# # Cross-partition maximum for the output scale moved from GpSimd to TensorE, with load reordering at the phase boundaries

A Trainium2 kernel in Tile, reviewed for correctness before it was run.

## The reference

~~~python
import jax, jax.numpy as jnp
from jax import lax
import numpy as np
D_MODEL = 1024
BATCH = 1
SEQ = 2048
DEPTH = 1
DEC_BATCH = 1
DEC_SEQ = 2048
PAST_LEN = 128
HEAD_DIM = 64
N_HEADS = 8
N_KV_HEADS = 2
Q_PER_KV = N_HEADS // N_KV_HEADS
ATTN_WIDTH = N_HEADS * HEAD_DIM
KV_WIDTH = N_KV_HEADS * HEAD_DIM
N_FGROUPS = 8
FGROUP_DIM = 64
F_WIDTH = N_FGROUPS * FGROUP_DIM
MIX_WIDTH = ATTN_WIDTH + F_WIDTH
IN_WIDTH = ATTN_WIDTH + 2 * KV_WIDTH + ATTN_WIDTH + F_WIDTH + F_WIDTH
PLE_DIM = 256
GRID_W = 64
Q_BLOCK = 128
ROPE_THETA = 10000.0
EPS = 1e-6
kernel_name = "hybrid_gqa_fnet_encoder"
def _rmsnorm(x, g):
    xf = x.astype(jnp.float32)
    xf = xf * lax.rsqrt(jnp.mean(xf * xf, axis=-1, keepdims=True) + EPS)
    return (xf * g.astype(jnp.float32)).astype(x.dtype)
def _axial_rope_tables(seq_len, dtype):
    rows = seq_len // GRID_W
    row = jnp.repeat(jnp.arange(rows, dtype=jnp.float32), GRID_W)
    col = jnp.tile(jnp.arange(GRID_W, dtype=jnp.float32), rows)
    half = HEAD_DIM // 2
    n_freq = half // 2
    inv_freq = ROPE_THETA ** (-jnp.arange(n_freq, dtype=jnp.float32) / n_freq)
    ang_r = row[:, None] * inv_freq[None, :]
    ang_c = col[:, None] * inv_freq[None, :]
    ang = jnp.concatenate([ang_r, ang_r, ang_c, ang_c], axis=-1)
    return jnp.cos(ang).astype(dtype), jnp.sin(ang).astype(dtype)
def _apply_axial_rope(x, cos, sin):
    x1, x2, x3, x4 = jnp.split(x, 4, axis=-1)
    rot = jnp.concatenate([-x2, x1, -x4, x3], axis=-1)
    return x * cos[None, :, None, :] + rot * sin[None, :, None, :]
def _blocked_gqa(q, k, v):
    B, S, _, _ = q.shape
    n_blk = S // Q_BLOCK
    scale = HEAD_DIM ** -0.5
    qb = q.reshape(B, n_blk, Q_BLOCK, N_KV_HEADS, Q_PER_KV, HEAD_DIM).transpose(1, 0, 3, 4, 2, 5)
    def one_block(qblk):
        s = jnp.einsum('bkgqd,bskd->bkgqs', qblk, k).astype(jnp.float32) * scale
        pr = jax.nn.softmax(s, axis=-1).astype(v.dtype)
        return jnp.einsum('bkgqs,bskd->bqkgd', pr, v)
    o = lax.map(one_block, qb)
    return o.transpose(1, 0, 2, 3, 4, 5).reshape(B, S, ATTN_WIDTH)
def _fourier_branch(f, w_fmix):
    B, S, _ = f.shape
    fg = f.reshape(B, S, N_FGROUPS, FGROUP_DIM).astype(jnp.float32)
    ff = jnp.real(jnp.fft.fft2(fg, axes=(1, 3), norm="ortho")).astype(f.dtype)
    fm = jnp.einsum('bsgc,gcd->bsgd', ff, w_fmix)
    return fm.reshape(B, S, F_WIDTH)
def _layer(h, p, g_norm, w_in, g_q, g_k, w_fmix, w_out, g_ple, w_ple_gate, w_ple):
    B, S, _ = h.shape
    u = _rmsnorm(h, g_norm)
    z = u @ w_in
    cuts = np.cumsum([ATTN_WIDTH, KV_WIDTH, KV_WIDTH, ATTN_WIDTH, F_WIDTH])
    q, k, v, ga, f, gf = jnp.split(z, [int(c) for c in cuts], axis=-1)
    q = q.reshape(B, S, N_HEADS, HEAD_DIM)
    k = k.reshape(B, S, N_KV_HEADS, HEAD_DIM)
    v = v.reshape(B, S, N_KV_HEADS, HEAD_DIM)
    cos, sin = _axial_rope_tables(S, h.dtype)
    q = _apply_axial_rope(_rmsnorm(q, g_q), cos, sin)
    k = _apply_axial_rope(_rmsnorm(k, g_k), cos, sin)
    a = _blocked_gqa(q, k, v) * jax.nn.silu(ga)
    fo = _fourier_branch(f, w_fmix) * jax.nn.silu(gf)
    h = h + jnp.concatenate([a, fo], axis=-1) @ w_out
    gate = jax.nn.sigmoid(_rmsnorm(h, g_ple) @ w_ple_gate)
    return h + (p @ w_ple) * gate
def _trunk(x, p, g_norm, w_in, g_q, g_k, w_fmix, w_out, g_ple, w_ple_gate, w_ple, g_final):
    h = x
    for i in range(DEPTH):
        h = _layer(h, p[i], g_norm[i], w_in[i], g_q[i], g_k[i], w_fmix[i], w_out[i],
                   g_ple[i], w_ple_gate[i], w_ple[i])
    return _rmsnorm(h, g_final)
def setup_inputs(seed: int = 0) -> dict:
    key = jax.random.key(seed)
    ks = jax.random.split(key, 16)
    f32 = jnp.float32
    nrm = lambda k, shape, s: jax.random.normal(k, shape, f32) * s
    return {
        "x_prompt": nrm(ks[0], (BATCH, SEQ, D_MODEL), 1.0),
        "x_sample": nrm(ks[1], (DEC_BATCH, DEC_SEQ, D_MODEL), 1.0),
        "p_prompt": nrm(ks[2], (DEPTH, BATCH, SEQ, PLE_DIM), 1.0),
        "p_sample": nrm(ks[3], (DEPTH, DEC_BATCH, DEC_SEQ, PLE_DIM), 1.0),
        "g_norm": 1.0 + nrm(ks[4], (DEPTH, D_MODEL), 0.02),
        "w_in": nrm(ks[5], (DEPTH, D_MODEL, IN_WIDTH), D_MODEL ** -0.5),
        "g_q": 1.0 + nrm(ks[6], (DEPTH, HEAD_DIM), 0.02),
        "g_k": 1.0 + nrm(ks[7], (DEPTH, HEAD_DIM), 0.02),
        "w_fmix": nrm(ks[8], (DEPTH, N_FGROUPS, FGROUP_DIM, FGROUP_DIM), FGROUP_DIM ** -0.5),
        "w_out": nrm(ks[9], (DEPTH, MIX_WIDTH, D_MODEL), MIX_WIDTH ** -0.5),
        "g_ple": 1.0 + nrm(ks[10], (DEPTH, D_MODEL), 0.02),
        "w_ple_gate": nrm(ks[11], (DEPTH, D_MODEL, D_MODEL), D_MODEL ** -0.5),
        "w_ple": nrm(ks[12], (DEPTH, PLE_DIM, D_MODEL), PLE_DIM ** -0.5),
        "g_final": 1.0 + nrm(ks[13], (D_MODEL,), 0.02),
    }
def reference(x_prompt, x_sample, p_prompt, p_sample, g_norm, w_in, g_q, g_k, w_fmix, w_out,
              g_ple, w_ple_gate, w_ple, g_final):
    y_prompt = _trunk(x_prompt, p_prompt, g_norm, w_in, g_q, g_k, w_fmix, w_out,
                      g_ple, w_ple_gate, w_ple, g_final)
    y_sample = _trunk(x_sample, p_sample, g_norm, w_in, g_q, g_k, w_fmix, w_out,
                      g_ple, w_ple_gate, w_ple, g_final)
    return (y_prompt, y_sample)
_drawn_inputs = setup_inputs
def setup_inputs(seed=0):
    import zlib
    import numpy as np
    out = dict(_drawn_inputs(seed))
    spreads = {}
    factors = {'g_norm': 7.738,
     'g_q': 8.0,
     'g_k': 8.0,
     'g_ple': 64.0,
     'g_final': 7.503,
     'p_prompt': 2.987,
     'p_sample': 2.979,
     'w_ple_gate': 4.461,
     'w_ple': 2.982}
    for name, (base, spread) in spreads.items():
        noise = np.random.default_rng([zlib.crc32(name.encode()), seed]).standard_normal(out[name].shape)
        drawn = base * np.exp(spread * noise) if base else spread * noise
        out[name] = __import__('jax').numpy.asarray(drawn.astype(out[name].dtype))
    for name, factor in factors.items():
        out[name] = (out[name] * factor).astype(out[name].dtype)
    return out
~~~

## The kernel before

This version passed the check below.

Parts that the change does not touch are left out, as marked.

~~~python
import math
from contextlib import ExitStack
import numpy as np
import concourse.bass as bass
import concourse.tile as tile
import concourse.bass_isa as bass_isa
from concourse import mybir
F32 = mybir.dt.float32
F16 = mybir.dt.float16
I32 = mybir.dt.int32
AF = mybir.ActivationFunctionType
ALU = mybir.AluOpType
AX = mybir.AxisListType
PSUM = bass.MemoryType.PSUM
SEQ = 2048
DM = 1024
NT = 16
HD = 64
EPS = 1e-6
U_SC = 2.0 ** 8
W_EXP = 14
QK_EXP = 9
V_SC = 2.0 ** -18
K_ONE = 2.0 ** 12
CAP = 5.0
FILL = 755.0
AHEAD = 13
PVG = 4
NBF = 5
NW = 16
AH = 2
FP = 2
RATE = 1.15
FIRST, SLOW = 30, 0.85
LAG = 3
P32 = 7
O4 = 6
MB = 2
PAD = 6
_E = mybir.EngineType
ALL = {_E.PE, _E.Activation, _E.DVE, _E.Pool, _E.SP}
# ... lines 42 to 55 left out
def shape_constants():
# ... lines 57 to 60 left out
    col = np.tile(np.arange(64, dtype=f), 32)
# ... lines 62 to 76 left out
    def spectrum(g, tok):
        re, im = np.zeros(128), np.zeros(128)
        m = tok % 128
        conj = m > 64
        mm = 128 - m if conj else m
        i, slot = (0, 1) if mm == 64 else (groups[g].index(mm), 0)
        for t in range(NT):
            back = t > 8
# ... lines 85 to 87 left out
            re[(2 * i + slot) * 16 + t], im[(2 * i + slot) * 16 + t] = w.real, w.imag
            if mm not in (0, 64):
                w = w * (-1j if conj != back else 1j)
                re[(2 * i + 1) * 16 + t], im[(2 * i + 1) * 16 + t] = w.real, w.imag
# ... lines 92 to 106 left out
    m12 = np.concatenate([m12, m12], -1)
    ident = np.eye(128)
    return dict(
        c_rope=np.ascontiguousarray(rope),
        c_dft1=c1.astype(f),
        c_dft2=c2.reshape(8, 128, 256).astype(f),
        c_dft2x=c2x.astype(f),
        c_m12=np.ascontiguousarray(m12.astype(f)),
        c_ident=ident.astype(f),
    )
class Build:
    def __init__(self, ctx, tc, a, y):
        self.ctx, self.tc, self.nc = ctx, tc, tc.nc
        self.a, self.y = a, y
        nc = self.nc
        ep = ctx.enter_context
        self.const = ep(tc.tile_pool(name="const", bufs=1))
        self.st = ep(tc.tile_pool(name="st", bufs=2))
        self.psF = ep(tc.tile_pool(name="psF", bufs=3, space=PSUM))
        self.psX, self.nx = None, 0
        self.dq, self.d1, self.nflush, self.bg = None, [], 0, iter(())
        self.slow, self.passed, self.step = [], set(), 0
        self.ahead = iter(())
        self.nw2k = 10
        self.sc = {}
        d = lambda n, s, t: nc.dram_tensor(n, s, t, kind="Internal").ap()
        self.qTd = [d(f"qTd{s}", (NT, 128, 8, 128), F16) for s in range(2)]
        self.kTd = [d(f"kTd{s}", (2, 128, NT // 2, 3, 128), F16) for s in range(2)]
        self.vd = [d(f"vd{s}", (2, 128, NT, 64), F32) for s in range(2)]
        self.gd = [d(f"gd{s}", (128, NT, 512), F32) for s in range(2)]
        self.gfd = [d(f"gfd{s}", (NT, 128, 512), F32) for s in range(2)]
        self.fod = [d(f"fod{s}", (NT, 128, 512), F32) for s in range(2)]
        self.agd = [d(f"agd{s}", (2, 512, SEQ), F32) for s in range(2)]
        self.bdd = d("bdd", (128, 2, 4, 128), F32)
        self.wd = {}
    def bank(self):
        self.nx += 1
        if self.psX is not None and self.nx % 8 < 5:
            return self.psX.tile([128, 512], F32, name="ps_x")
        return self.psF.tile([128, 512], F32, name="ps_f")
    def defer(self, fn, first=False):
        if self.dq is None:
            fn()
            return [-1]
        tk = [None]
        def go():
            fn()
            tk[0] = self.nflush
        (self.d1 if first else self.dq).append(go)
        return tk
    def defer_slow(self, fn):
# ... lines 158 to 161 left out
        def go():
            fn()
            tk[0] = self.nflush - 1
        self.slow.append(go)
        return tk
    def run_slow(self, n):
# ... lines 168 to 173 left out
    def flush(self):
        self.flush1()
        q, self.dq = self.dq, []
        for fn in q:
            fn()
        self.nflush += 1
    def after(self, ticket, more=0):
        while self.dq is not None and (ticket[0] is None or self.nflush <= ticket[0] + more):
            yield None
    def keep(self, name, shape, dt=F32):
        return self.const.tile(shape, dt, name=name, tag=name)
    def rsqrt(self, x, n, u="", e=None, st=None):
        st = st or self.st
        e = e or self.nc.vector
        tl = lambda m: st.tile([128, n], F32, name=f"rs{u}{n}_{m}", tag=f"rs{u}{n}_{m}", bufs=2)
# ... lines 189 to 207 left out
    def pow2(self, name, m, exp):
        nc, st = self.nc, self.st
        mm = st.tile([128, 1], F32, name="p2_mm")
        nc.gpsimd.partition_all_reduce(mm[:], m, 128, bass_isa.ReduceOp.max)
        return self.pow2_all(name, mm, exp)
    def pow2_all(self, name, mm, exp):
        nc, st = self.nc, self.st
        p = st.tile([128, 1], F32, name="p2_p")
# ... lines 216 to 232 left out
    def weights(self, blocks, stage, ahead):
# ... lines 234 to 243 left out
        for b, (name, src, cols, g, dest) in enumerate(blocks):
            mx = st.tile([128, 8], F32, name="w_mx")
# ... lines 246 to 249 left out
            if g is not None:
                m2 = st.tile([128, 8], F32, name="w_m2")
                nc.vector.tensor_tensor(out=m2[:], in0=mx[:], in1=g[:], op=ALU.mult)
                mx = m2
            m1 = st.tile([128, 1], F32, name="w_m1")
            nc.vector.tensor_reduce(out=m1[:], in_=mx[:], op=ALU.max, axis=AX.X, apply_absolute_value=True)
            mm = st.tile([128, 1], F32, name="p2_mm")
# ... lines 257 to 260 left out
            if g is not None:
                gs = st.tile([128, 8], F32, name="w_gs")
# ... lines 263 to 274 left out
    def weight_far(self, name, src, cols, g, pool):
        nc, st = self.nc, self.st
        sl, ahead, nk = {}, AH, src.shape[0] // 128
        def load(j):
            if j < 2 * nk:
                sl[j] = pool.tile([128, 512], F32, name="w_st", tag="w2k", bufs=self.nw2k)
# ... lines 281 to 284 left out
        mx = st.tile([128, 8], F32, name="w_mx")
# ... lines 286 to 291 left out
        def scale():
            m = mx
            if g is not None:
                m = st.tile([128, 8], F32, name="w_m2")
                nc.vector.tensor_tensor(out=m[:], in0=mx[:], in1=g[:], op=ALU.mult)
            m1 = st.tile([128, 1], F32, name="w_m1")
# ... lines 298 to 300 left out
            if g is not None:
                gs = st.tile([128, 8], F32, name="w_gs")
# ... lines 303 to 305 left out
        self.wd[name] = nc.dram_tensor("wd_" + name, (128, 2, nk, cols), F16, kind="Internal").ap()
        for _ in range(3):
            yield
        for k in range(nk):
            load(k + nk + ahead)
            w = sl.pop(k + nk)
            o = pool.tile([128, 2, 512], F16, name="w_o", tag="w2k", bufs=self.nw2k)
# ... lines 313 to 319 left out
    def embed_rows(self, pool):
        nc, st = self.nc, self.st
        src = [self.a[n].rearrange("a o (t r) d -> r (a o t) d", t=NT) for n in ("p_prompt", "p_sample")]
        self.ptd = nc.dram_tensor("ptd", (2 * NT, 128, 4, 128), F16, kind="Internal").ap()
        self.pb = self.keep("pb", [128, 2 * NT])
        tl = {}
        def load(i):
            if i < NT:
                tl[i] = pool.tile([128, 2, 256], F32, name="p_in", tag="w2k", bufs=self.nw2k)
# ... lines 329 to 334 left out
        for i in range(NT):
# ... lines 336 to 341 left out
            f = st.tile([128, 2], F32, name="p_f")
# ... lines 343 to 345 left out
            hl = pool.tile([128, 2, 2, 256], F16, name="p_hl", tag="w2k", bufs=self.nw2k)
# ... lines 347 to 352 left out
            pT = pool.tile([128, 2, 4, 128], F16, name="p_T", tag="w2k", bufs=self.nw2k)
# ... lines 354 to 357 left out
    def transpose_hl(self, hl, out):
        self.nc.sync.dma_start_transpose(out.rearrange("p b k r -> p (b k) r"), hl[:].rearrange("p b c -> p (b c)"))
    def mm(self, ps, lhs, rhs, n=512, ks=8):
        i = 0
        for k in range(ks):
# ... lines 363 to 368 left out
    def load_dft1x(self, pool, dma):
        self.dft1x = pool.tile([128, 2, 128], F32, name="dft1x", bufs=1)
        for i in range(2):
            dma(self.dft1x[:, i], self.a["c_dft1"][i])
    def setup(self, tmp):
# ... lines 374 to 382 left out
        for n in ("g_q", "g_k"):
            self.gb[n] = tmp.tile([128, 64], F32, name="b_" + n)
            nc.gpsimd.dma_start(self.gb[n][:], a[n].to_broadcast([128, 64]))
        self.dft1 = tmp.tile([128, 128], F32, name="dft1", bufs=1)
# ... lines 387 to 389 left out
    def setup2(self, tmp):
        nc, a, st = self.nc, self.a, self.st
        self.gqk = []
        for n in ("g_q", "g_k"):
            gb = self.gb[n]
            m = st.tile([128, 1], F32, name="g_m")
# ... lines 396 to 399 left out
            t = tmp.tile([128, 128], F32, name=n + "_t")
# ... lines 401 to 406 left out
    def channel_map(self, pool):
        nc, a = self.nc, self.a
        tl = lambda n, *s: pool.tile(list(s), F32, name=n, tag="w2k", bufs=self.nw2k)
# ... lines 410 to 459 left out
    def project(self, P, PU, W, early, wkv, wq, wga, bg, mid):
        nc, st = self.nc, self.st
        CH, NC = 2, NT // 2
# ... lines 463 to 470 left out
        def load_rope(i):
            c = steps[i][1]
            RT[i] = P.tile([128, 2, CH, 128], F32, name="rt", bufs=2)
# ... lines 474 to 478 left out
        def load_x(i, tt):
                s, c = steps[i]
                x = PU.tile([128, DM], F32, name="x", bufs=5)
                nc.sync.dma_start(x[:], self.xrow(s, c * CH + tt))
                X.setdefault(i, []).append(x)
        def sq_u(i):
            SU[i] = st.tile([128, CH], F32, name="n_su", bufs=3)
            for tt in range(CH):
                j = P.tile([128, 2 * DM], F16, name="jk", tag="sq", bufs=1)
                nc.scalar.activation(j[:, :DM], X[i][tt][:], AF.Square, accum_out=SU[i][:, tt:tt + 1])
        def square_z(i):
            sq = P.tile([128, CH, 10, 64], F32, name="sq", tag="sq", bufs=1)
            nc.scalar.activation(sq[:], Z[i][0][:], AF.Square)
            return sq
        def newton(iq, iu, sq):
            ms = P.tile([128, 11 * CH], F32, name="n_ms", bufs=2)
            q, u = ms[:, :10 * CH].rearrange("p (t h) -> p t h", t=CH), ms[:, 10 * CH:]
            if sq is not None:
                ss = P.tile([128, CH, 10], F32, name="q_ss", bufs=2)
# ... lines 498 to 511 left out
            if sq is not None:
                rq = r[:, :10 * CH].rearrange("p (t h) -> p t h", t=CH)
                rs = P.tile([128, CH, 10], F32, name="q_rs", bufs=2)
# ... lines 515 to 518 left out
        def hi_u(i):
            HL[i] = []
            for tt in range(CH):
                hl = PU.tile([128, 2, DM], F16, name="hl", bufs=2)
                nc.scalar.activation(hl[:, 0, :], X[i][tt][:], AF.Copy, scale=R[i][:, tt:tt + 1])
                HL[i].append(hl)
        def lo_u(i, tt):
            s, c = steps[i]
            if tt == 0:
                U[i] = P.tile([128, CH, 2, 8, 128], F16, name="uc", bufs=3)
# ... lines 529 to 544 left out
        def mm_tile(i, tt):
            s, c = steps[i]
            t = c * CH + tt
            if tt == 0:
                Z[i] = (P.tile([128, CH, 10, 64], F32, name="z", bufs=2),
                        P.tile([128, CH, 2, 64], F32, name="vs", bufs=2))
# ... lines 551 to 558 left out
            def late():
                nc.vector.tensor_reduce(out=self.vmax[s][:, t:t + 1], in_=pkv[:, 128:256], op=ALU.max, axis=AX.X,
                                        apply_absolute_value=True)
                stores_next.append(lambda: nc.sync.dma_start(
                    self.vd[s][:, :, t, :].rearrange("v p d -> p v d"), vs[:, tt]))
            VL[i, tt] = late
        def norm_q(i, rs):
            rope_tables(i)
            QN[i] = qn = P.tile([128, CH, 10, 64], F32, name="qn", bufs=1)
            nc.gpsimd.tensor_tensor(out=qn[:], in0=Z[i][0][:], in1=rs[:].unsqueeze(3).to_broadcast([128, CH, 10, 64]),
                                    op=ALU.mult)
            T1[i] = t1 = P.tile([128, CH, 10, 64], F32, name="t1", bufs=2)
# ... lines 571 to 576 left out
        def rope_q(i):
            qn, t1, rt = QN.pop(i), T1[i], RT.pop(i)
            t2 = P.tile([128, CH, 10, 64], F32, name="t2", bufs=1)
# ... lines 580 to 589 left out
            KD[i] = kd = P.tile([128, CH, 2, 64], F32, name="kd", bufs=1)
# ... lines 591 to 595 left out
        def hi_q(i):
            t1 = T1[i]
            qs = P.tile([128, CH, 8, 2, 64], F16, name="qs", bufs=1)
            ks = P.tile([128, 2, 3, CH, 64], F16, name="ks", bufs=1)
# ... lines 600 to 603 left out
        def lo_q(i):
# ... lines 605 to 609 left out
            KS[i] = P.tile([128, CH, 2, 64], F32, name="ksum", bufs=1)
# ... lines 611 to 613 left out
            nc.vector.tensor_tensor(out=KS[i][:], in0=t1[:, :, 8:10, :], in1=res[:], op=ALU.subtract)
            nc.vector.tensor_tensor(out=qs[:, :, :, 1, :], in0=t1[:, :, 0:8, :], in1=qs[:, :, :, 0, :], op=ALU.subtract)
            for tt in range(CH):
                t = c * CH + tt
                qT = P.tile([128, 8, 128], F16, name="qT", bufs=2)
                nc.sync.dma_start_transpose(qT[:], qs[:, tt].rearrange("p h b d -> p (h b d)"))
                stores_next.append(lambda t=t, qT=qT: nc.sync.dma_start(self.qTd[s][t], qT[:]))
            kT = P.tile([128, 2, 3, 128], F16, name="kT", bufs=1)
            nc.sync.dma_start_transpose(kT[:].rearrange("p v y r -> p (v y) r"),
                                        ks[:].rearrange("p v y t d -> p (v y t d)"))
            stores_next.append(lambda: nc.sync.dma_start(self.kTd[s][:, :, c].rearrange("v p y r -> p v y r"), kT[:]))
        def sweep_part(us):
            while us > 0 and sweeps:
                try:
                    us -= next(sweeps[0])
                    if done:
                        done.append(True)
                        if len(done) % NBF == 0:
                            next(bg, None)
# ... lines 633 to 636 left out
        sweeps, done = [], []
        def append(i):
            sweeps.append(self.sweep_chunk(*steps[i], U.pop(i), P, self.WF))
        def make_u(i, iq=None):
            sq = square_z(iq) if iq is not None else None
            rs = newton(iq, i, sq)
            hi_u(i)
            for tt in range(CH):
                lo_u(i, tt)
            if iq is not None:
                norm_q(iq, rs)
        def until(g, word):
            while next(g) != word:
                pass
        def iteration(i):
            nonlocal stores, stores_next
            if ok(i + 4):
                load_x(i + 4, 0)
            if ok(i - 1):
                load_rope(i - 1)
            stores, stores_next = stores_next, []
            for f in stores:
                f()
# ... lines 660 to 667 left out
            if ok(i - 2):
                rope_q(i - 2)
            rs = None
            if ok(i - 1) or ok(i + 2):
                rs = newton(i - 1 if ok(i - 1) else None, i + 2 if ok(i + 2) else None, sq)
            if ok(i):
                mm_tile(i, 0)
            sweep_part(1000.0 if i < n else (6.0, 9.0, 5.0, 100.0)[i - n])
            if ok(i - 1):
                norm_q(i - 1, rs)
            if ok(i + 2):
                hi_u(i + 2)
# ... lines 680 to 687 left out
            if ok(i):
                mm_tile(i, 1)
                append(i)
            if i == n - 3:
                early()
            if i == n + 3:
                self.drain(bg)
                self.drain(self.ahead)
                for f in stores_next:
                    f()
                del stores_next[:]
        both = lambda f, i: [f(i, tt) for tt in range(CH)]
        both(load_x, 0)
        until(wkv, "loaded")
        both(load_x, 1)
# ... lines 703 to 736 left out
        for x in ((0, 1), (1, 0), (1, 1)):
            VL.pop(x)()
        for f in stores_next:
            f()
        del stores_next[:]
        append(0)
        until(bg, "split")
        sweep_part(10.4)
# ... lines 745 to 751 left out
        next(bg)
        done.append(True)
        sweep_part(11.6)
        mid()
# ... lines 756 to 766 left out
    def sweep_f(self, s, c, uc, pool, W):
        nc = self.nc
        CH = 2
        w2k = lambda n, k=512: pool.tile([128, 512], F32, name=n, tag="w2k", bufs=self.nw2k)
        F = {}
# ... lines 772 to 792 left out
    def sweep_ga(self, s, c, uc, pool, W):
        nc = self.nc
        CH = 2
        w2k = lambda n, k=512: pool.tile([128, 512], F32, name=n, tag="w2k", bufs=self.nw2k)
# ... lines 797 to 807 left out
    def silu2(self, out, z, half, th, then):
# ... lines 809 to 811 left out
        self.defer(lambda: nc.vector.scalar_tensor_tensor(out=out, in0=th[:, :n], scalar=1.0, in1=z,
                                                          op0=ALU.add, op1=ALU.mult), True)
        self.defer(then)
    def fourier2(self, pool, hook):
        nc = self.nc
        w2k = lambda n: pool.tile([128, 512], F32, name=n, tag="w2k", bufs=self.nw2k)
        def tiles(dma, i, y, dram, sb, load):
# ... lines 819 to 822 left out
            else:
                for g in range(2):
                    go(dram[s][8 * g, 64 * y:64 * y + 64], sb[64 * g:64 * g + 64])
        C, G, GF, todo = {}, {}, {}, []
        def load_c(t):
            C[t] = pool.tile([128, 2, 128], F32, name="c2", bufs=FP + 1)
# ... lines 829 to 833 left out
        def load_gf(t, y):
            GF[t, y] = w2k("gf_in")
            tiles(nc.sync.dma_start, t, y, self.gfd, GF[t, y], True)
        def loads(t):
            if t < 16:
                todo.extend([lambda: load_c(t), lambda: load_g(t, 0), lambda: load_g(t, 1)])
            if 0 <= t - 1 < 16:
                todo.extend([lambda: load_gf(t - 1, 0), lambda: load_gf(t - 1, 1)])
        def step():
            for _ in range(-(-len(todo) // 4) if len(todo) > 4 else 1):
                if todo:
                    todo.pop(0)()
        def mix(t, fT, fx):
            fo = [w2k("fo") for _ in range(2)]
            for y in (1, 0):
                ps = self.bank()
                for r in range(4):
                    o = ps[:, r * 128:(r + 1) * 128]
                    x = fx if y else None
                    nc.tensor.matmul(o, fT[:, r, y, :], self.bd[:, y, r, :], start=True, stop=x is None)
                    if x is not None:
                        nc.tensor.matmul(o, x[:, r, :], self.bd[:, 0, r, :], start=False, stop=True)
                if y:
                    nc.scalar.activation(fo[1][:], ps[:], AF.Copy)
# ... lines 858 to 864 left out
            def fin():
                for y in range(2):
                    c = 2 * (t % 8) + y
                    nc.vector.tensor_reduce(out=self.fmax[t // 8][:, c:c + 1], in_=fo[y][:], op=ALU.max,
                                            axis=AX.X, apply_absolute_value=True)
                    tiles(nc.sync.dma_start, t, y, self.fod, fo[y], False)
            self.defer(both, True)
            self.tick = self.defer(lambda: self.defer(lambda: self.defer(lambda: self.defer(fin))))
            step()
            yield 0.86
        cx = pool.tile([128, 128], F32, name="c2x", bufs=1)
        nc.sync.dma_start(cx[:], self.a["c_dft2x"])
        for t in range(FP):
            loads(t)
        while todo:
            todo.pop(0)()
        for _ in range(3):
            yield None
        prev = iter(())
        for t in range(16):
            if t == 10:
                yield from self.after(half, 3)
                yield "half"
            loads(t + FP)
            g, c = [G.pop((t, i)) for i in range(2)], C.pop(t)
            fT = pool.tile([128, 4, 2, 128], F32, name="fT", bufs=2)
            fx = None
            for i in range(2):
                ps = self.bank()
                for r in range(4):
                    nc.tensor.matmul(ps[:, r * 128:(r + 1) * 128], g[i][:, r * 128:(r + 1) * 128], c[:, i, :],
                                     start=True, stop=True)
                nc.scalar.activation(fT[:, :, :, 64 * i:64 * i + 64], ps[:].rearrange("p (r y d) -> p r y d", r=4, y=2),
                                     AF.Copy, scale=self.sc["h_gf"][:])
# ... lines 899 to 904 left out
            if t % 8 == 0:
                if t:
                    half = self.tick
                fx = pool.tile([128, 4, 128], F32, name="fx", bufs=1)
                ps = self.bank()
                for r in range(4):
                    nc.tensor.matmul(ps[:, r * 128:(r + 1) * 128], g[0][:, r * 128:(r + 1) * 128], cx[:],
                                     start=True, stop=True)
                nc.scalar.activation(fx[:], ps[:].rearrange("p (r d) -> p r d", r=4), AF.Copy,
                                     scale=self.sc["h_gf"][:])
                yield 0.86
            prev = mix(t, fT, fx)
        yield from prev
        yield from self.after(self.tick, 3)
    def unit_order(self):
        units = []
# ... lines 921 to 928 left out
    def attention(self, kvp):
# ... lines 930 to 934 left out
        def load_kv(s, kv):
            for b in range(2):
                k = kvp.tile([128, 4, 3, 128], F16, name=f"k{kv}", bufs=2)
                for h in range(2):
                    nc.sync.dma_start(k[:, 2 * h:2 * h + 2], self.kTd[s][kv][:, 4 * b + 2 * h:4 * b + 2 * h + 2])
                kt[s, kv, b] = k
            for b in range(2):
                v = kvp.tile([128, 8, 64], F32, name=f"v{kv}", bufs=2)
                nc.sync.dma_start(v[:], self.vd[s][kv][:, 8 * b:8 * b + 8])
                vt[s, kv, b] = v
        def load_q(u):
            s, kv, t = units[u]
            q1, q2 = [(pool if u > 1 else kvp).tile([128, 4, 128], F16, name=f"q{b}" if u > 1 else f"q{b}_0",
# ... lines 948 to 953 left out
        def scores(u, j):
            s, kv, t = units[u]
            P[u, j] = p = pool.tile([128, 2, 512], F32, name="p32", bufs=P32)
# ... lines 957 to 959 left out
            if j == 0:
                S[u] = [self.psS.tile([128, 512], F32, name="ps_s") for e in range(2)]
# ... lines 962 to 968 left out
            if j == 1:
                ACC[u] = pool.tile([128, 2, 512], F32, name="acc", bufs=2)
# ... lines 971 to 979 left out
        def maxima(u, k, first=False):
            s, kv, t = units[u]
            h, half = k // 2, k % 2
            if first:
                ps = [self.psX.tile([128, 512], F32, name="ps_x")[:] for _ in range(2)]
            else:
                pm = self.psM.tile([128, 1024], F32, name="ps_m")
                ps = [pm[:, c * 512:(c + 1) * 512] for c in range(2)]
            for c in range(2):
                sl = slice(64 * c, 64 * c + 64)
                nc.tensor.matmul(ps[c], Q[u][0][sl, h, :], kt[s, kv, half][sl, :, 0, :], start=True, stop=True)
            if k == 0:
                MX[u] = st.tile([128, 4, 2, 2 if first else 1], F32, name="a_mx", tag=f"a_mx{int(first)}", bufs=2)
# ... lines 993 to 996 left out
            for c, x in enumerate(ps if first else [pm[:]]):
                nc.vector.reduce_max(MX[u][:, h, half, c:c + 1], x, axis=AX.X)
            if k < 7:
                return
            mx = MX.pop(u)
            m = st.tile([128, 4], F32, name="a_m4", bufs=2)
            nc.vector.tensor_reduce(out=m[:], in_=mx[:].rearrange("p h a b -> p h (a b)"), op=ALU.max, axis=AX.X)
            M4[u] = m
        def negate(u):
# ... lines 1006 to 1008 left out
        def max_rows(u):
            ps = self.bank()
            nc.tensor.matmul(ps[:, 0:128], nm[:], self.ident[:], start=True, stop=True)
            MR[u] = mr = kvp.tile([128, 4, 128], F16, name="mr", bufs=1)
            nc.vector.tensor_tensor(out=mr[:], in0=ps[:, 0:128].unsqueeze(1).to_broadcast([128, 4, 128]),
                                    in1=own[:].unsqueeze(2).to_broadcast([128, 4, 128]), op=ALU.mult)
        def pv(u, j0):
            s, kv, t = units[u]
            if j0 == 0:
                O[u] = self.psO.tile([128, 512], F32, name="ps_o")
            o = O[u]
            for j in range(j0, j0 + PVG):
                p = P.pop((u, j))
                for e in range(2):
                    c = 2 * j + e
                    nc.tensor.matmul(o[64 * e:64 * e + 64, :], vt[s, kv, c // 8][:, c % 8, :], p[:, e, :],
                                     start=(j == 0), stop=(j == 7))
            if j0 + PVG == 8:
# ... lines 1027 to 1030 left out
        def gather(u):
            o = O.pop(u)
            tb = pool.tile([128, 2, 128], F32, name="tb", bufs=1)
            at = pool.tile([128, 2, 128], F32, name="at", bufs=2)
# ... lines 1035 to 1039 left out
            def add():
                for e in range(2):
                    sl = slice(64 * e, 64 * e + 64)
                    nc.vector.scalar_tensor_tensor(out=at[sl], in0=ov[sl, e], scalar=self.sc["a_scale"][sl, :],
                                                   in1=tb[sl], op0=ALU.mult, op1=ALU.add)
            self.defer(lambda: self.defer(add))
        def sums(u):
            s, kv, t = units[u]
            acc, at = ACC.pop(u), AT.pop(u)
            av = acc[:, 0, :].rearrange("p (c e q) -> p e c q", e=2, q=128)
            ps = self.bank()
            for e in range(2):
                nc.tensor.matmul(ps[64 * e:64 * e + 64, 0:256], ones[:], av[:, e], start=True, stop=True)
            r, x = ps[:, 256:512], at[:].rearrange("p c q -> p (c q)")
            nc.vector.reciprocal(r, ps[:, 0:256])
            nc.vector.tensor_tensor(out=x, in0=x, in1=r, op=ALU.mult)
            def store():
                nc.sync.dma_start(self.agd[s][0, kv * 256:(kv + 1) * 256, t * 128:(t + 1) * 128].rearrange(
                    "(c p) q -> p c q", p=128), at[:])
                self.passed.add((s, kv, t))
            self.defer(store)
        for kv in range(2):
            load_kv(0, kv)
            load_q(kv)
        nm = kvp.tile([128, 128], F32, name="nm", bufs=1)
        nc.gpsimd.memset(nm[:], 0.0)
        kone = kvp.tile([128, 128], F16, name="kone", bufs=1)
        nc.gpsimd.memset(kone[:], K_ONE)
        own = kvp.tile([128, 4], F32, name="own", bufs=1)
        nc.gpsimd.tensor_tensor(out=own[:], in0=self.ident[:, 0:4], in1=self.ident[:, 64:68], op=ALU.add)
        def lead(g):
            v, k = divmod(g + AHEAD, 8)
# ... lines 1072 to 1080 left out
            for g in range(-AHEAD, 0):
                yield from lead(g)
                yield
                turn(g)
        self.ahead = leads()
        pool = yield 0.0
        ones = pool.tile([128, 64], F32, name="ones", bufs=1)
        nc.gpsimd.memset(ones[:], 1.0)
        fresh = {last[0, kv]: kv for kv in range(2)}
        for g in range(8 * n + 7):
            self.step = g
            self.flush()
            u, j = g // 8, g % 8
            if j == 0 and 0 <= u and u + 2 < n:
# ... lines 1095 to 1102 left out
            heavy = (g - 1) % PVG == PVG - 1 and 0 <= g - 1 < 8 * n
            if heavy:
                self.run_slow(2 if j == 0 else 1)
                pv((g - 1) // 8, (g - 1) % 8 - PVG + 1)
            turn(g)
            yield 0 if heavy else RATE if g >= 8 * n // 2 else 1 if g > FIRST else SLOW
    def mix_max(self, s):
        nc, st = self.nc, self.st
        m = st.tile([128, 4], F32, name="mx4")
        nc.vector.tensor_reduce(out=m[:, 0:1], in_=self.tmax[s][:], op=ALU.max, axis=AX.X)
        nc.vector.tensor_reduce(out=m[:, 1:2], in_=self.vmax[s][:], op=ALU.max, axis=AX.X)
        nc.vector.tensor_reduce(out=m[:, 2:3], in_=self.fmax[s][:], op=ALU.max, axis=AX.X)
        mm = st.tile([128, 4], F32, name="mx4r")
        nc.gpsimd.partition_all_reduce(mm[:, 0:3], m[:, 0:3], 128, bass_isa.ReduceOp.max)
        return mm
    def mix_scale(self, s, mm):
        nc, st = self.nc, self.st
        b = st.tile([128, 1], F32, name="mxb")
        nc.vector.tensor_scalar(out=b[:], in0=mm[:, 0:1], scalar1=mm[:, 1:2], scalar2=self.sc["a_bound"][:],
                                op0=ALU.mult, op1=ALU.mult)
        nc.vector.tensor_tensor(out=b[:], in0=b[:], in1=mm[:, 2:3], op=ALU.max)
        sc, inv = self.pow2_all(f"mix{s}", b, W_EXP)
        iv = [self.mul1(f"mixo{s}{n}", inv[:], self.sc[f"wo{n}"][:]) for n in range(2)]
        return sc, iv
    def mix(self, s, out):
        sc = []
        yield from self.after(self.defer(lambda: sc.append(self.mix_max(s))), 1)
        yield from self.after(self.defer(lambda: out.append(self.mix_scale(s, sc[0]))))
    def outp(self, pool0, ow, open_pool):
        nc, st = self.nc, self.st
        N2 = 2 * NT
        yv = [self.y[s].rearrange("o (t r) d -> t (o r) d", t=NT) for s in range(2)]
        X, M, PT, HT, IN, TK, TM = ({} for _ in range(7))
        ok = lambda t: 0 <= t < N2
        def load(t):
            ag = pool0.tile([128, 3, 4, 128], F32, name="ag", bufs=1)
            IN[t] = ag
            d = self.agd[t // NT].rearrange("a (k p) c -> a p k c", p=128)[:, :, :, t % NT * 128:(t % NT + 1) * 128]
            return [
# ... lines 1142 to 1144 left out
                *[lambda: None] * PAD,
                lambda: TM.update({t: self.defer(lambda: nc.gpsimd.tensor_tensor(
                    out=ag[:, 0], in0=ag[:, 0], in1=ag[:, 2], op=ALU.mult))}),
            ]
        def load_x(t):
            X[t] = pool.tile([128, DM], F32, name="h", bufs=4)
            nc.sync.dma_start(X[t][:], self.xrow(t // NT, t % NT))
        def split(t):
            ag = IN.pop(t)[:, 0:2].rearrange("p a k q -> p (a k) q")
            msc = mix[t // NT][0]
            mh = pool0.tile([128, 2, 8, 128], F16, name="mh", bufs=MB)
            fT = pool0.tile([128, 2, 4, 128], F16, name="mT", bufs=MB)
# ... lines 1157 to 1165 left out
        def load_p(t):
            PT[t] = pool.tile([128, 4, 128], F16, name="pT", bufs=2)
            nc.sync.dma_start(PT[t][:], self.ptd[t])
        def out1(t, n):
            ps = self.bank()
            mh, fT = M[t]
            yield from self.mm(ps[:], lambda b, k: mh[:, b, k, :] if k < 4 else fT[:, b, k - 4, :], lambda b, k: ow[f"wo{n}"][b][:, k, :])
            x = X[t]
            TK[t] = self.defer(lambda: nc.vector.scalar_tensor_tensor(
                out=x[:, n * 512:(n + 1) * 512], in0=ps[:], scalar=mix[t // NT][1][n][:], in1=x[:, n * 512:(n + 1) * 512],
                op0=ALU.mult, op1=ALU.add), True)
        def out3(t, n):
            sl = slice(n * 512, (n + 1) * 512)
            ps = self.bank()
            yield from self.mm(ps[:], lambda b, k: HT[t][:, b, k, :], lambda b, k: ow[f"pg{n}"][b][:, k, :])
            th = pool.tile([128, 512], F32, name="th", bufs=1)
            nc.scalar.activation(th[:], ps[:], AF.Tanh, scale=self.sc[f"h_pg{n}"][:])
            pp = self.bank()
            for _ in self.mm(pp[:], lambda b, k: PT[t][:, 2 * b + k, :], lambda b, k: wp[n][:, b, k, :], ks=2):
                pass
            x, h = X[t], self.sc[f"p_wp{n}"][:, t:t + 1]
            def fin():
                nc.vector.scalar_tensor_tensor(out=pp[:], in0=th[:], scalar=1.0, in1=pp[:], op0=ALU.add, op1=ALU.mult)
                nc.vector.scalar_tensor_tensor(out=x[:, sl], in0=pp[:], scalar=h, in1=x[:, sl],
                                               op0=ALU.mult, op1=ALU.add)
            TK[t] = self.defer(fin)
            yield 1.28
        def square(t, u, ss):
            if u == 0:
                sq = pool.tile([128, 2, DM], F16, name="h_hl", bufs=1)[:, 0, :]
            else:
                sq = pool.tile([128, DM], F16, name="sq", bufs=1)[:]
            nc.scalar.activation(sq, X[t][:], AF.Square, accum_out=ss[:, u:u + 1])
        def norm(ss):
            ms = st.tile([128, 2], F32, name="h_ms")
# ... lines 1201 to 1203 left out
            q = st.tile([128, 1], F32, name="h_r")
# ... lines 1205 to 1216 left out
        def out2(t, q):
            hl = pool.tile([128, 2, DM], F16, name="h_hl", bufs=1)
            HT[t] = hT = pool.tile([128, 2, 8, 128], F16, name="hT", bufs=2)
# ... lines 1220 to 1260 left out
        for t in range(N2 + 2):
            ss = st.tile([128, 2], F32, name="h_ss")
# ... lines 1263 to 1331 left out
    def run(self):
# ... lines 1333 to 1335 left out
        pool = lambda n, b=1, **k: tc.tile_pool(name=n, bufs=b, reuse_waits="tile", **k)
        w_stack = ExitStack()
        with pool("psA", 5, space=PSUM) as self.psX, pool("A", side="right") as A:
            with pool("A1", side="right") as A1:
                u_stack = ExitStack()
                AU = u_stack.enter_context(pool("AU", side="right"))
                def early():
                    u_stack.close()
                    KV = w_stack.enter_context(pool("kv"))
# ... lines 1345 to 1348 left out
                for n in ("q", "kv"):
                    W[n] = A.tile([128, 2, 8, cols[n][1] - cols[n][0]], F16, name="wr_" + n)
# ... lines 1351 to 1354 left out
                WP = w_stack.enter_context(pool("wts", 3))
                held = {}
                def places(tags, m):
                    def stage(k, cols):
                        if k % m == 0:
                            tag, n = tags[k // m]
                            held[tag, k // m] = A1.tile([128, m, cols], F32, name="w_" + tag, tag=tag, bufs=n)
# ... lines 1362 to 1366 left out
                def stage(k, cols):
                    return A1.tile([128, 512], F32, name="w_st", tag="w2k", bufs=self.nw2k)[:, :cols]
                def wtile(n):
                    def go():
                        self.WF[n] = WP.tile([128, 2, 8, 512], F16, name="w_" + n, tag="w16")
# ... lines 1372 to 1380 left out
                def rest():
                    wf = self.weights([block(n, wtile(n)) for n in ("f", "gf")], stage, 8)
                    for g, scale in ((wf, self.scale_f), (wf, self.scale_gf), (wga, self.scale_ga)):
                        for x in g:
# ... lines 1385 to 1387 left out
                            if x == "split":
                                break
                    yield True
                    for n in range(2):
                        c = slice(n * 512, (n + 1) * 512)
# ... lines 1393 to 1401 left out
        att_stack = ExitStack()
        WP1 = w_stack.enter_context(pool("wts1"))
        AP = att_stack.enter_context(pool("att"))
        self.psS = att_stack.enter_context(pool("psS", 2, space=PSUM))
        self.psM = att_stack.enter_context(pool("psM", 1, space=PSUM))
        self.psO = att_stack.enter_context(pool("psO", 1, space=PSUM))
        fill_stack = ExitStack()
        def att():
            yield self.atts.send(AP)
            yield from self.atts
        def fill():
            self.nw2k = NW
            C0 = fill_stack.enter_context(pool("C0", side="right"))
            with pool("B", side="right") as B:
                self.bd = B.tile([128, 2, 4, 128], F32, name="bd")
                nc.sync.dma_start(self.bd[:], self.bdd)
                ow = {}
                def wload(n, k, pool):
                    if k == 0:
                        w = pool.tile([128, 2, 8, 512], F16, name="w_" + n, tag="w16")
                        ow[n] = [w[:, b] for b in range(2)]
                    for b in range(2):
# ... lines 1424 to 1428 left out
                def hook(n=1):
                    calls.append(n)
                    for _ in range(n if n > 1 else len(calls) % 2):
                        if wl:
                            wl.pop(0)()
                out, go = iter(()), None
                for us in self.fourier2(B, hook):
                    if us == "half":
                        out = self.outp(C0, ow, lambda: fill_stack.enter_context(pool("C", side="right")))
                        continue
                    go = go or next(out, None)
                    yield us
                hook(16)
            while not go:
                yield None
                go = next(out)
# ... lines 1445 to 1450 left out
        with pool("psD", 5, space=PSUM) as self.psX:
            self.drain(f)
        fill_stack.close()
        w_stack.close()
    def out_consts(self, pool):
        nc, a = self.nc, self.a
        wp = [pool.tile([128, 2, 2, 512], F16, name=f"wp{n}") for n in range(2)]
        gfin = pool.tile([128, DM], F32, name="gfin")
        return (wp, gfin), [lambda n=n: nc.sync.dma_start(wp[n][:], self.wd[f"wp{n}"]) for n in range(2)] + [
            lambda: nc.sync.dma_start(gfin[:], a["g_final"].rearrange("(o d) -> o d", o=1).to_broadcast([128, DM]))]
_INS = ["x_prompt", "x_sample", "p_prompt", "p_sample", "g_norm", "w_in", "g_q", "g_k", "w_fmix", "w_out",
        "g_ple", "w_ple_gate", "w_ple", "g_final"]
_CONSTS = ["c_rope", "c_dft1", "c_dft2", "c_dft2x", "c_m12", "c_ident"]
# ... lines 1464 to 1477 left out
def kernel(**inputs):
# ... lines 1479 to 1483 left out
    for name, arr in src.items():
        arrays[f"in_{name}"] = arr
        args[name] = nc.dram_tensor(f"in_{name}", arr.shape, mybir.dt.from_np(arr.dtype), kind="ExternalInput").ap()
    outs = [nc.dram_tensor(f"out_{i}", (1, SEQ, DM), F32, kind="ExternalOutput").ap() for i in range(2)]
# ... lines 1488 to 1492 left out
~~~

## The change

The change shortens the start of the attention phase and removes a slow GpSimd partition reduction from the output scaling. The final drain of `stores_next` in the projection is set to the GpSimd queue, but the list is empty by then, so the last q and k stores still go out on the sync queue. The Fourier stage issues its first data loads ahead of `c2x` and `bd`. `mix` finds the three maxima by transposing them through an identity matmul, reducing on VectorE, and broadcasting the diagonal back with a ones matmul.

~~~diff
--- before.py
+++ after.py
@@ -123,8 +123,9 @@
         self.const = ep(tc.tile_pool(name="const", bufs=1))
         self.st = ep(tc.tile_pool(name="st", bufs=2))
         self.psF = ep(tc.tile_pool(name="psF", bufs=3, space=PSUM))
         self.psX, self.nx = None, 0
+        self.last_stores = nc.sync
         self.dq, self.d1, self.nflush, self.bg = None, [], 0, iter(())
         self.slow, self.passed, self.step = [], set(), 0
         self.ahead = iter(())
         self.nw2k = 10
@@ -616,13 +617,13 @@
             for tt in range(CH):
                 t = c * CH + tt
                 qT = P.tile([128, 8, 128], F16, name="qT", bufs=2)
                 nc.sync.dma_start_transpose(qT[:], qs[:, tt].rearrange("p h b d -> p (h b d)"))
-                stores_next.append(lambda t=t, qT=qT: nc.sync.dma_start(self.qTd[s][t], qT[:]))
+                stores_next.append(lambda t=t, qT=qT: self.last_stores.dma_start(self.qTd[s][t], qT[:]))
             kT = P.tile([128, 2, 3, 128], F16, name="kT", bufs=1)
             nc.sync.dma_start_transpose(kT[:].rearrange("p v y r -> p (v y) r"),
                                         ks[:].rearrange("p v y t d -> p (v y t d)"))
-            stores_next.append(lambda: nc.sync.dma_start(self.kTd[s][:, :, c].rearrange("v p y r -> p v y r"), kT[:]))
+            stores_next.append(lambda: self.last_stores.dma_start(self.kTd[s][:, :, c].rearrange("v p y r -> p v y r"), kT[:]))
         def sweep_part(us):
             while us > 0 and sweeps:
                 try:
                     us -= next(sweeps[0])
@@ -692,8 +693,9 @@
                 early()
             if i == n + 3:
                 self.drain(bg)
                 self.drain(self.ahead)
+                self.last_stores = nc.gpsimd
                 for f in stores_next:
                     f()
                 del stores_next[:]
         both = lambda f, i: [f(i, tt) for tt in range(CH)]
@@ -872,13 +874,15 @@
             self.tick = self.defer(lambda: self.defer(lambda: self.defer(lambda: self.defer(fin))))
             step()
             yield 0.86
         cx = pool.tile([128, 128], F32, name="c2x", bufs=1)
-        nc.sync.dma_start(cx[:], self.a["c_dft2x"])
         for t in range(FP):
             loads(t)
-        while todo:
-            todo.pop(0)()
+            while todo:
+                todo.pop(0)()
+            if t == 0:
+                nc.sync.dma_start(cx[:], self.a["c_dft2x"])
+                nc.sync.dma_start(self.bd[:], self.bdd)
         for _ in range(3):
             yield None
         prev = iter(())
         for t in range(16):
@@ -1048,9 +1052,9 @@
             acc, at = ACC.pop(u), AT.pop(u)
             av = acc[:, 0, :].rearrange("p (c e q) -> p e c q", e=2, q=128)
             ps = self.bank()
             for e in range(2):
-                nc.tensor.matmul(ps[64 * e:64 * e + 64, 0:256], ones[:], av[:, e], start=True, stop=True)
+                nc.tensor.matmul(ps[64 * e:64 * e + 64, 0:256], self.ones[:], av[:, e], start=True, stop=True)
             r, x = ps[:, 256:512], at[:].rearrange("p c q -> p (c q)")
             nc.vector.reciprocal(r, ps[:, 0:256])
             nc.vector.tensor_tensor(out=x, in0=x, in1=r, op=ALU.mult)
             def store():
@@ -1083,10 +1087,10 @@
                 yield
                 turn(g)
         self.ahead = leads()
         pool = yield 0.0
-        ones = pool.tile([128, 64], F32, name="ones", bufs=1)
-        nc.gpsimd.memset(ones[:], 1.0)
+        self.ones = pool.tile([128, 64], F32, name="ones", bufs=1)
+        nc.gpsimd.memset(self.ones[:], 1.0)
         fresh = {last[0, kv]: kv for kv in range(2)}
         for g in range(8 * n + 7):
             self.step = g
             self.flush()
@@ -1105,17 +1109,13 @@
                 self.run_slow(2 if j == 0 else 1)
                 pv((g - 1) // 8, (g - 1) % 8 - PVG + 1)
             turn(g)
             yield 0 if heavy else RATE if g >= 8 * n // 2 else 1 if g > FIRST else SLOW
-    def mix_max(self, s):
-        nc, st = self.nc, self.st
-        m = st.tile([128, 4], F32, name="mx4")
+    def mix_max(self, s, m):
+        nc = self.nc
         nc.vector.tensor_reduce(out=m[:, 0:1], in_=self.tmax[s][:], op=ALU.max, axis=AX.X)
         nc.vector.tensor_reduce(out=m[:, 1:2], in_=self.vmax[s][:], op=ALU.max, axis=AX.X)
         nc.vector.tensor_reduce(out=m[:, 2:3], in_=self.fmax[s][:], op=ALU.max, axis=AX.X)
-        mm = st.tile([128, 4], F32, name="mx4r")
-        nc.gpsimd.partition_all_reduce(mm[:, 0:3], m[:, 0:3], 128, bass_isa.ReduceOp.max)
-        return mm
     def mix_scale(self, s, mm):
         nc, st = self.nc, self.st
         b = st.tile([128, 1], F32, name="mxb")
         nc.vector.tensor_scalar(out=b[:], in0=mm[:, 0:1], scalar1=mm[:, 1:2], scalar2=self.sc["a_bound"][:],
@@ -1124,11 +1124,25 @@
         sc, inv = self.pow2_all(f"mix{s}", b, W_EXP)
         iv = [self.mul1(f"mixo{s}{n}", inv[:], self.sc[f"wo{n}"][:]) for n in range(2)]
         return sc, iv
     def mix(self, s, out):
-        sc = []
-        yield from self.after(self.defer(lambda: sc.append(self.mix_max(s))), 1)
-        yield from self.after(self.defer(lambda: out.append(self.mix_scale(s, sc[0]))))
+        nc, st = self.nc, self.st
+        m = self.small.tile([128, 64], F32, name="mx4", bufs=1)
+        nc.gpsimd.memset(m[:], 0.0)
+        yield from self.after(self.defer(lambda: self.mix_max(s, m)))
+        ps = self.bank()
+        nc.tensor.matmul(ps[0:64, 0:128], m[:], self.ident[:], start=True, stop=True)
+        r, mm = [st.tile([128, 4], F32, name=f"mx4{b}", bufs=1) for b in "rs"]
+        nc.vector.memset(r[:], 0.0)
+        nc.vector.tensor_reduce(out=r[0:64, 0:1], in_=ps[0:64, 0:128], op=ALU.max, axis=AX.X)
+        nc.vector.tensor_scalar(out=m[:], in0=self.ident[:, 0:64], scalar1=r[:, 0:1], scalar2=None, op0=ALU.mult)
+        yield from self.after([self.nflush])
+        ps = self.bank()
+        for e in range(2):
+            nc.tensor.matmul(ps[64 * e:64 * e + 64, 0:64], self.ones[:], m[:], start=True, stop=True)
+        nc.vector.tensor_copy(mm[:, 0:3], ps[:, 0:3])
+        yield None
+        yield from self.after(self.defer(lambda: out.append(self.mix_scale(s, mm))))
     def outp(self, pool0, ow, open_pool):
         nc, st = self.nc, self.st
         N2 = 2 * NT
         yv = [self.y[s].rearrange("o (t r) d -> t (o r) d", t=NT) for s in range(2)]
@@ -1410,12 +1424,11 @@
             yield self.atts.send(AP)
             yield from self.atts
         def fill():
             self.nw2k = NW
-            C0 = fill_stack.enter_context(pool("C0", side="right"))
+            self.small = C0 = fill_stack.enter_context(pool("C0", side="right"))
             with pool("B", side="right") as B:
                 self.bd = B.tile([128, 2, 4, 128], F32, name="bd")
-                nc.sync.dma_start(self.bd[:], self.bdd)
                 ow = {}
                 def wload(n, k, pool):
                     if k == 0:
                         w = pool.tile([128, 2, 8, 512], F16, name="w_" + n, tag="w16")
~~~

## The check

The check is the build for the chip, then a run in the instruction-level simulator with its race detector on. The run must end, and the outputs must be finite and agree with the reference within bounds. The ways it can end:

A. it passes
B. a data race: two accesses to the same memory (SBUF, PSUM or DRAM) that nothing orders, a PSUM bank conflict among them
C. a semaphore race: a wait that different increments can meet, or an increment or clear that is not ordered with a wait and can change what the wait sees
D. deadlock or hang: instructions wait on each other for ever, whether the build finds the cycle, the simulator stops, or the run times out
E. NaN or inf turns up in an output or on the way
F. wrong values: finite, but they differ from the reference by more than the check allows
G. a read of memory that was never written or still holds another tile's data, or an access out of bounds
H. the build refuses the kernel: no space, an operand or instruction that the hardware rules do not allow, or a check of the builder such as low-precision accumulation
I. the chip stops the program with an error

## The review, before the run

**The new maximum, step by step.** `m` is [128, 64], zeroed in full by `nc.gpsimd.memset(m[:], 0.0)`, and `mix_max` then fills columns 0 to 2.
- The first matmul writes `ps[0:64, 0:128]` as `m`ᵀ times the identity. Rows 0 to 2 hold the 128 per-partition maxima and rows 3 to 63 hold zeros.
- The reduction reads exactly the written region into `r[0:64, 0:1]`. `r` was set to zero over all 128 partitions, so the later read of `r[:, 0:1]` meets no unwritten byte.
- `m = ident[:, 0:64] * r` puts r[j] on the diagonal. Summing over partitions with `self.ones` gives r[j] in column j of every output partition.
- The two halves, `64 * e`, cover partitions 0 to 127, so `ps[:, 0:3]` is fully written.

Each sum has one non-zero term, so fp32 adds no meaningful error. The inputs are maxima of magnitudes, so the padding zeros do not change the result. `mix_scale` receives the same three columns as before.

**PSUM.** Both `start=True` matmuls of the broadcast share a bank but write different 32-partition quadrants. The Trainium skill's PSUM page limits the clear to the written quadrants, so neither harms the other. `sums` already uses this form. Both `bank()` tiles are consumed by VectorE instructions issued immediately after, with no deferral in between. They therefore add no slot cycle to the three `psF` slots.

**Order through the deferral.** `after(self.defer(...))` returns only after the flush that ran `mix_max`, so the transpose follows the writes of `m` in code order. With `dq` set to None, `defer` runs at once and the waits fall through, which keeps the same order. The added `yield None` looks like the yields that `after` already makes.

**Reuse.** `mx4`, `mx4r` and `mx4s` have one slot each. The second `mix` must wait for the first one's readers, and none of those depends on the second call. What survives a call is `sc` and `iv`, not `mm`.

**Stores on GpSimd.** The lambdas read `self.last_stores` when called, so only what is left for the final drain of `stores_next` could move, and the stores of the last `lo_q` have already gone out on `nc.sync` at the top of that iteration. The dtypes match (F16 to F16), so no cast arises. The Trainium skill's DMA page says queues do not order transfers, but the old version already depended on tracked dependencies for `qTd` and `kTd`. The slot reuse of `qT` and `kT` is tracked the same way.

**Fourier loads.** `self.bd` is allocated before `fourier2` starts and is now loaded inside it, ahead of the first Fourier `mix`. `cx` is loaded before the `fx` matmuls. The w2k tiles are still first written in the same order: t = 0, then t = 1.

**Least trusted place: the lifetime of `self.ones`.** It lives in the pool sent into `attention`, which is `AP` on `att_stack`. `mix(1)` runs somewhere in the omitted body of `outp`. If that came after `att_stack` closed, the matmul would use a tile from a closed pool.
- `out1` and `out3` cost about 23 µs a tile: 4 × 24 matmuls at 0.213 µs, plus 2 × 1.28.
- If `FILL = 755.0` is the microseconds of fill work spread over 519 steps, that is about 1.45 µs a step, or 16 steps a tile. This is exactly the attention's pace for two kv units.
- The `passed` set suggests the same chase. Tile 16 of `outp` would then come well inside the attention.
- If the yielded rates were taken as raw microseconds, the budget would be about 417 µs. `outp` would reach only tile 14 or 15 by the end, which is uncomfortably close.

`fmax[1]` is complete when `fourier2` ends, so an early call is possible too.

**Space.** `m` adds 256 bytes per partition to `C0`. The `st` pool shrinks, because four small slots become two. The attention phase looks nearly full by a rough count, so a refusal is possible. Putting `m` in `C0` rather than in `st` suggests the space was considered.

Chances: A 80%, B 2%, C 1%, D 4%, E 1%, F 2%, G 4%, H 6%, I 0%.

Forecast: A

## The result

The version passed the check. It also gave the right result on a Trainium2 chip.

## Which parts matter

Each of these was run through the same check:

- the change without its part at lines 620 to 624 (from `stores_next.append(lambda t=t, qT=qT: nc.sync.dma_start(self.qTd[s][t]`) of the kernel before: passed the check

## Why

The whole version passed the check and gave the right result on a chip. The explanations below come from the printed lines. Only one part was also left out in a run.

**Zero padding in the new maximum.** `m` is [128, 64], and `mix_max` writes only columns 0 to 2. `nc.gpsimd.memset(m[:], 0.0)` covers the rest, and `nc.vector.memset(r[:], 0.0)` covers partitions 64 to 127 of `r`.
- Both are needed. In `m = ident[:, 0:64] * r`, a NaN in r[p] fills all of row p, because NaN times zero is NaN. The ones matmul sums over all 128 partitions, so columns 0 to 2 would become NaN as well.
- Dropping either memset would therefore leave unwritten bytes feeding the sum. Not run.

**Reuse of `m` inside one call.** The transpose reads `m`, then `tensor_scalar` overwrites it. The data chain orders this: the matmul writes `ps`, the reduction reads `ps` and writes `r`, and the overwrite reads `r`. The broadcast matmuls read the new `m` afterwards. Tile tracks these accesses.

**Deferral.** `yield from self.after(self.defer(lambda: self.mix_max(s, m)))` resumes only once `mix_max` has run. While work is being deferred, tracing the transpose without that wait would put the matmul before the maxima in code order, so it would read only zeros. Not run. The later `after([self.nflush])` waits one flush when `dq` is live; data tracking, not this wait, orders the matmul behind the overwrite.

**Shared bank.** The two broadcast matmuls write `ps[64 * e:64 * e + 64, 0:64]`, which lie in different quadrants, and each is a complete group. `tensor_copy` then reads only columns 0 to 2, which are written on all 128 partitions.

**`self.ones`.** It is set after `pool = yield 0.0` in `attention` and lives in `AP` on `att_stack`.
- During attention the pools use `psF` 3 banks, `psS` 2, `psM` 2 (1024 fp32 is two banks) and `psO` 1, which is all 8.
- `psD` later needs 5, so `att_stack` must be closed before `with pool("psD", 5, space=PSUM)`.
- A broadcast traced after that point would use a tile from a closed pool. The call sites of `mix` are in omitted lines, so the pass shows only that no fault arose, not how much margin there is.

**Last stores.** The lambdas look up `self.last_stores` when called, and it becomes `nc.gpsimd` just before the final drain of `stores_next`. The stores of the last `lo_q` have already gone out on `nc.sync` at the top of that iteration, so the list is empty there and no q or k store moves.
- The q and k stores are F16 to F16 copies without a transpose, so both kinds of queue allow them.
- The transposes printed here stay on `nc.sync`, so the change adds no second transposing stream.
- The run that left out this rerouting also passed, so the pass neither depends on it nor is endangered by it.

**Fourier loads.** Draining `todo` inside the loop keeps the order t = 0, then t = 1. `cx` and `self.bd` are loaded before the first matmuls that read them, and the `bd` tile exists before `fourier2` starts.

**Space.** The extra 256 bytes per partition of `mx4` in `C0` fitted, since the build accepted the kernel.

The evidence does not isolate the new maximum, the Fourier load order or the `ones` lifetime. It also says nothing about speed.

## On a chip

A simulator pass leaves open, among other things, state that differs on a device: the Trainium skill's PSUM page says data and written-bits persist from the previous kernel. The new groups all begin with `start=True` and read back only columns and partitions they wrote, and the reported chip run was correct. No timing is shown, so whether the reordering pays is open.

## The review in hindsight

The forecast of A was right. The deciding step was tracing the diagonal broadcast with shapes: zeroed `m`, zeroed `r`, one non-zero term per sum, and `ps[:, 0:3]` written on all partitions.

One supporting reason did not bear on its conclusion, which was true. The review said "The inputs are maxima of magnitudes, so the padding zeros do not change the result." The padding sits in columns 3 to 63 of `m`, which become separate rows after the transpose, so it never enters the maxima of rows 0 to 2, whatever their sign. The zeros matter for the ones matmul, where a NaN among unwritten values would spread to every column. The review checked that `r` was initialised but did not work out that effect.

Naming the lifetime of `self.ones` as the least trusted place was reasonable. The review argued it from estimated pace. The bank count, 3 + 2 + 2 + 1 in attention against 3 + 5 afterwards, would have fixed the latest point by which `att_stack` must be closed. The position of `mix(1)` remains in omitted lines.

## What to carry to other kernels

When a cross-partition reduction is rebuilt from an identity matmul and a ones matmul, check that every element of both operands is written, because a zero coefficient does not remove a NaN. When a tile is promoted to an attribute so that another generator can use it, find where its pool closes; counting PSUM banks across phases can show the latest point at which it can close. When stores move to another DMA queue, check for casts and transposes, and rely on tracked dependencies or completion semaphores rather than on queue order.
